# A change to a kernel

A Trainium2 kernel in Tile. Each change is traced through the code before it is run; then its result is given, and at the end why.

## The inputs

From the reference program:

~~~python
D_MODEL = 2048
BATCH = 1
SEQ = 256
DEPTH = 1
HEAD_DIM = 64
N_Q_HEADS = (D_MODEL // 2) // HEAD_DIM
N_KV_HEADS = N_Q_HEADS // 4
GROUP = N_Q_HEADS // N_KV_HEADS
ATTN_WIDTH = N_Q_HEADS * HEAD_DIM
KV_WIDTH = N_KV_HEADS * HEAD_DIM
CONV_WIDTH = D_MODEL // 2
CONV_K = 3
WINDOW = 128
BLOCK = 128
ROPE_THETA = 500000.0
ROT_DIM = HEAD_DIM // 4
D_FF = ((8 * D_MODEL // 3 + 255) // 256) * 256
RMS_EPS = 1e-6
ATTN_SCALE = HEAD_DIM ** -0.5
NEG_INF = -1e30
IN_WIDTHS = (CONV_WIDTH, CONV_WIDTH, CONV_WIDTH, ATTN_WIDTH, KV_WIDTH, KV_WIDTH, D_MODEL, D_MODEL)
IN_SPLITS = tuple(int(s) for s in np.cumsum(IN_WIDTHS)[:-1])
IN_TOTAL = int(sum(IN_WIDTHS))
kernel_name = "hybrid_macaron_conv_swa_gated"
_drawn_inputs = setup_inputs
def setup_inputs(seed: int = 0) -> dict:
    key = jax.random.key(seed)
    ks = jax.random.split(key, 18)
    f32 = jnp.float32
    def w(k, shape, fan_in):
        return jax.random.normal(k, shape, f32) * (fan_in ** -0.5)
    def gain(k, n):
        return 1.0 + 0.02 * jax.random.normal(k, (DEPTH, n), f32)
    return {
        "x": jax.random.normal(ks[0], (BATCH, SEQ, D_MODEL), f32),
        "g_ffn1": gain(ks[1], D_MODEL),
        "w_gu1": w(ks[2], (DEPTH, D_MODEL, 2 * D_FF), D_MODEL),
        "w_down1": w(ks[3], (DEPTH, D_FF, D_MODEL), D_FF),
        "g_mix": gain(ks[4], D_MODEL),
        "w_in": w(ks[5], (DEPTH, D_MODEL, IN_TOTAL), D_MODEL),
        "conv_w": w(ks[6], (DEPTH, CONV_K, CONV_WIDTH), CONV_K),
        "q_norm_g": gain(ks[7], HEAD_DIM),
        "k_norm_g": gain(ks[8], HEAD_DIM),
        "sinks": 0.5 * jax.random.normal(ks[9], (DEPTH, N_Q_HEADS), f32),
        "w_out_conv": w(ks[10], (DEPTH, CONV_WIDTH, D_MODEL), CONV_WIDTH),
        "w_out_attn": w(ks[11], (DEPTH, ATTN_WIDTH, D_MODEL), ATTN_WIDTH),
        "w_o": w(ks[12], (DEPTH, D_MODEL, D_MODEL), D_MODEL),
        "g_ffn2": gain(ks[13], D_MODEL),
        "w_gu2": w(ks[14], (DEPTH, D_MODEL, 2 * D_FF), D_MODEL),
        "w_down2": w(ks[15], (DEPTH, D_FF, D_MODEL), D_FF),
    }
def setup_inputs(seed=0):
    import zlib
    import numpy as np
    out = dict(_drawn_inputs(seed))
    spreads = {}
    factors = {'g_ffn1': 5.321,
     'g_mix': 3.378,
     'q_norm_g': 101.589,
     'k_norm_g': 38.704,
     'sinks': 64.0,
     'g_ffn2': 23.92}
    for name, (base, spread) in spreads.items():
        noise = np.random.default_rng([zlib.crc32(name.encode()), seed]).standard_normal(out[name].shape)
        drawn = base * np.exp(spread * noise) if base else spread * noise
        out[name] = __import__('jax').numpy.asarray(drawn.astype(out[name].dtype))
    for name, factor in factors.items():
        out[name] = (out[name] * factor).astype(out[name].dtype)
    return out
~~~

## The kernel

This version passes the check below. Parts that the changes do not touch are left out, as marked.

~~~python
from contextlib import ExitStack
import numpy as np
import concourse.bacc as bacc
import concourse.bass as bass
import concourse.tile as tile
from concourse import mybir
from concourse._compat import with_exitstack
from concourse.bass_utils import run_bass_kernel_spmd
from concourse.masks import make_identity
F32 = mybir.dt.float32
F32R = mybir.dt.float32r
AF = mybir.ActivationFunctionType
ALU = mybir.AluOpType
AX = mybir.AxisListType
PSUM = bass.MemoryType.PSUM
P = 128
D = 2048
S = 256
# ... lines 19 to 25 stand in the diff
GRP = NQ // NKV
CW = 1024
NC8 = CW // P
CK = 3
ROT = 16
THETA = 500000.0
EPS = 1e-6
NEG = -1e30
SCALE = HD ** -0.5
NCH = 512
UKT = NCH // P
ND = D // NCH
# ... lines 38 to 43 stand in the diff
def hybrid_layer(ctx: ExitStack, tc: tile.TileContext, a: dict, out: bass.AP):
    nc = tc.nc
    const = ctx.enter_context(tc.tile_pool(name="const", bufs=1))
    keep = ctx.enter_context(tc.tile_pool(name="keep", bufs=1))
    wraw = ctx.enter_context(tc.tile_pool(name="wraw", bufs=BUFS))
    wsplit = ctx.enter_context(tc.tile_pool(name="wsplit", bufs=BUFS))
    work = ctx.enter_context(tc.tile_pool(name="work", bufs=2))
    small = ctx.enter_context(tc.tile_pool(name="small", bufs=2))
    ps_mm = ctx.enter_context(tc.tile_pool(name="ps_mm", bufs=2, space=PSUM))
    ps_t = ctx.enter_context(tc.tile_pool(name="ps_t", bufs=2, space=PSUM))
    ps_a = ctx.enter_context(tc.tile_pool(name="ps_a", bufs=1, space=PSUM))
    gains = const.tile([P, 3, NKD], F32, name="gains")
    nc.scalar.dma_start(gains, a["gains"])
    x_res = keep.tile([P, TB, D], F32, name="x_res")
    convw = const.tile([P, NC8, CK], F32, name="convw")
    qkg = const.tile([P, 2, HD], F32, name="qkg")
    sinks = const.tile([P, NQ], F32, name="sinks")
    rope = const.tile([P, TB, 2, ROT // 2], F32, name="rope")
    warm = const.tile([P, 1], F32, name="warm")
    nc.vector.memset(warm, 0.0)
    nc.scalar.activation(warm, warm, AF.Silu)
# ... lines 65 to 68 left out
    wake = ps_t.tile([P, NCH], F32, tag="tr", name="wake")
    for _ in range(WAKE):
# ... lines 71 to 81 left out
    def split(dst, src):
        nc.scalar.copy(dst[0], src)
        nc.vector.tensor_tensor(dst[1], src, dst[0].bitcast(F32), op=ALU.subtract)
    def halves(cat, k0, k1):
        return cat[:, k0:k1, 0], cat[:, k0:k1, 1]
    def transpose4(srcs, name):
        pt = ps_t.tile([P, 2, S], F32, tag="tr", name=name)
        for j in range(2):
            for t in range(TB):
                nc.tensor.transpose(
                    pt[:, j, t * P:(t + 1) * P], srcs[t][:, j * P:(j + 1) * P], ident
                )
        return pt
    pending, posts = [], []
    def run(queue, n=1):
        for _ in range(min(n, len(queue))):
            queue.pop(0)()
    class Feed:
        def __init__(self):
# ... lines 101 to 114 stand in the diff
            while self.fetched < min(upto, len(self.groups)):
                g = self.fetched
                self.fetched += 1
                dram, c0, ws, hook = self.groups[g]
                raw = wraw.tile([P, RAW], F32, tag="raw", name="raw")
                o = 0
                for w in ws:
                    nc.sync.dma_start(raw[:, o:o + w], dram[:, o:o + w])
                    if hook:
# ... lines 124 to 141 stand in the diff
    feed = Feed()
    def by_token(x, kts, name, step, apart=False, hold=posts):
        if apart:
            ps = [ps_a.tile([P, NCH], F32, tag=tag, name=name) for tag in ("sc", "po")]
        else:
            both = ps_mm.tile([P, TB, NCH], F32, tag="mm", name=name)
# ... lines 148 to 154 stand in the diff
                for j in range(nk):
                    k = k0 + j
                    js = slice(j * NCH, (j + 1) * NCH)
                    nc.tensor.matmul(ps[t], x[:, k, 0, ts], hi[:, js], start=k == 0, stop=False)
                    nc.tensor.matmul(ps[t], x[:, k, 0, ts], lo[:, js], start=False, stop=False)
                    nc.tensor.matmul(ps[t], x[:, k, 1, ts], hi[:, js], start=False, stop=k == kts - 1)
            k0 += nk
            run(pending)
        hold.append(lambda: step(ps))
    def by_column(x, kts, name, *steps):
# ... lines 165 to 171 stand in the diff
                    o = (2 * (k - k0) + b) * P
                    whi, wlo = hi[:, o:o + P], lo[:, o:o + P]
                    both = x[:, k].rearrange("p h s -> p (h s)")
                    last = k == kts - 1
                    if last:
                        nc.tensor.matmul(ps[:, b, :S], wlo, x[:, k, 0], start=False, stop=False)
                    nc.tensor.matmul(ps[:, b], whi, both, start=k == 0, stop=last)
                    if not last:
                        nc.tensor.matmul(ps[:, b, :S], wlo, x[:, k, 0], start=False, stop=False)
            k0 += nk
            run(pending)
        box = []
        def fold():
            t = work.tile([P, 2, S], F32, tag="fold", name=f"{name}_t")
            nc.scalar.copy(t, ps[:, :, S:])
            s = work.tile([P, 2, S], F32, tag="sum", name=f"{name}_s", bufs=4)
            nc.vector.tensor_tensor(s, ps[:, :, :S], t, op=ALU.add)
            box.append(s)
            steps[0](s)
        posts.append(fold)
        posts.extend(lambda f=f: f(box[0]) for f in steps[1:])
    def rsqrt(v, shape, name):
        y = small.tile(shape, F32, name=f"{name}_y")
        t = small.tile(shape, F32, name=f"{name}_t")
        nc.scalar.activation(y, v, AF.Sqrt)
        nc.vector.reciprocal(y, y)
        nc.vector.tensor_tensor(t, y, y, op=ALU.mult)
        nc.vector.tensor_tensor(t, t, v, op=ALU.mult)
        nc.vector.tensor_scalar(t, t, -0.5, 1.5, op0=ALU.mult, op1=ALU.add)
        nc.vector.tensor_tensor(y, y, t, op=ALU.mult)
        return y
# ... lines 203 to 208 stand in the diff
            g = gains[:, self.which, k:k + 1]
            nc.scalar.activation(self.h[:, k, 0], src, AF.Copy, scale=g)
            nc.vector.scalar_tensor_tensor(
                self.h[:, k, 1], src, g, self.h[:, k, 0].bitcast(F32), op0=ALU.mult, op1=ALU.subtract
            )
        def scaled(self, s, engine=nc.vector):
            assert self.spread_done
            engine.tensor_tensor(
                s, s, self.rows.unsqueeze(1).broadcast_to([P, 2, S]), op=ALU.mult
            )
        def finish(self, ssq):
            v = small.tile([P, TB], F32, name="var")
            nc.vector.tensor_scalar(v, ssq, 1.0 / D, EPS, op0=ALU.mult, op1=ALU.add)
            self.rstd = rsqrt(v, [P, TB], "rs")
            self.diag = small.tile([P, TB, P], F32, name="diag", bufs=1)
            for t in range(TB):
                nc.vector.tensor_scalar(self.diag[:, t], ident, self.rstd[:, t:t + 1], None, op0=ALU.mult)
        def spread(self):
            pt = ps_t.tile([P, 2, S], F32, tag="tr", name="spread")
            for t in range(TB):
# ... lines 229 to 234 stand in the diff
            self.dram = xT
            self.xT = pool.tile([P, NKD, S], F32, name="xT")
# ... lines 237 to 246 stand in the diff
            dst = self.pool.tile([P, 4, S], F32, tag="sq", name="sq", bufs=2) if c else self.acc
            nc.scalar.activation(dst, x, AF.Square)
            if c:
                nc.gpsimd.tensor_tensor(self.acc, self.acc, dst, op=ALU.add)
        def sums(self):
            nc.vector.tensor_tensor(self.acc[:, :2], self.acc[:, :2], self.acc[:, 2:], op=ALU.add)
            nc.vector.tensor_tensor(self.acc[:, 0], self.acc[:, 0], self.acc[:, 1], op=ALU.add)
        def total(self):
            pt = ps_t.tile([P, TB], F32, tag="tr", name="ssq")
            for t in range(TB):
                nc.tensor.matmul(
                    pt[:, t:t + 1], self.acc[:, 0, t * P:(t + 1) * P], ones[:, :1], start=True, stop=True
                )
            self.finish(pt)
    class NormOfTokens(Norm):
        def __init__(self, which):
            super().__init__(which)
            self.ssq = small.tile([P, TB, ND], F32, name="ssq")
        def stats(self, n):
            for t in range(TB):
                junk = work.tile([P, NCH], F32, tag="fold", name="junk")
                nc.scalar.activation(
                    junk, x_res[:, t, n * NCH:(n + 1) * NCH], AF.Square,
                    accum_out=self.ssq[:, t, n:n + 1],
                )
        def total(self):
            ssq = small.tile([P, TB], F32, name="ssqs")
            nc.vector.tensor_reduce(ssq, self.ssq, axis=AX.X, op=ALU.add)
            self.finish(ssq)
        def turn(self, c):
            col = c * 2 * P
            pt = transpose4([x_res[:, t, col:col + 2 * P] for t in range(TB)], "xt")
            for j in range(2):
                self.part(2 * c + j, pt[:, j])
    def add_ffn(w_gu, w_down, first=None):
# ... lines 282 to 293 stand in the diff
    def add_mixer():
        for n in range(3):
            feed.add(a["w_qkv"][n], NKD * NCH)
        for n in range(NC8 + NC8 // 2):
            feed.add(a["w_mix"][n], NKD * 2 * P)
        for c in range(NKD // 2):
            for b, w in enumerate((a["w_oc"], a["w_oa"])):
                feed.add(a["w_mix"][NC8 + NC8 // 2 + 2 * c + b], NKD * 2 * P)
# ... lines 302 to 342 stand in the diff
                    cols = slice(n * NCH, (n + 1) * NCH)
                    for t in range(TB):
                        xs = x_res[:, t, cols]
                        nc.vector.scalar_tensor_tensor(xs, ps[t], 0.5, xs, op0=ALU.mult, op1=ALU.add)
                        if final:
                            nc.sync.dma_start(out_rows[t * P:(t + 1) * P, cols], xs)
                    if after and last:
                        after(n)
                by_token(act, units * UKT, "dn", add, apart=final and n == ND - 1)
    box = {}
    def into(which):
        def after(n):
            if n == 0:
                box[which] = NormOfTokens(which)
# ... lines 357 to 371 stand in the diff
            cols = slice(n * NCH, (n + 1) * NCH)
            nc.sync.dma_start(x_res[:, :, cols], a["x"][:, cols].rearrange("(t p) d -> p t d", p=P))
        def fetch_consts():
# ... lines 375 to 381 stand in the diff
        QW = TB * NH * HD
        qall = mix.tile([P, 3, QW], F32, tag="mA", name="qall")
        qk = qall[:, 0].rearrange("p (t h d) -> p t h d", t=TB, h=NH)
        qn = qall[:, 1].rearrange("p (t h d) -> p t h d", t=TB, h=NH)
        qT = qall[:, 2].rearrange("p (i s) -> p i s", s=S)
        qk_ssq = mix.tile([P, TB, NH], F32, name="qk_ssq")
        v_sb = mix.tile([P, TB, NKV * HD], F32, name="v_sb")
        for c in range(3):
            w = NCH if c < 2 else NKV * HD
            h0, nh = c * 8, w // HD
            def take(ps, c=c, w=w, h0=h0, nh=nh):
                for t in range(TB):
                    r = norm2.rstd[:, t:t + 1]
                    nc.scalar.activation(
                        qk[:, t, h0:h0 + nh].rearrange("p h d -> p (h d)"), ps[t][:, :w], AF.Copy, scale=r
                    )
                    if c == 2:
                        nc.scalar.activation(v_sb[:, t], ps[t][:, w:], AF.Copy, scale=r)
            by_token(norm2.h, NKD, "qkv", take)
        HR = ROT // 2
        def qk_stats(t):
            nc.scalar.activation(qn[:, t], qk[:, t], AF.Square)
            nc.vector.tensor_reduce(qk_ssq[:, t], qn[:, t], axis=AX.X, op=ALU.add)
        def qk_rstd():
            nc.vector.tensor_scalar(qk_ssq, qk_ssq, 1.0 / HD, EPS, op0=ALU.mult, op1=ALU.add)
            box["q_rs"] = rsqrt(qk_ssq, [P, TB, NH], "qrs")
            for t in range(TB):
                qk_norm(t)
                qk_rope(t)
        def qk_norm(t):
            nc.gpsimd.tensor_tensor(
                qk[:, t], qk[:, t], box["q_rs"][:, t].unsqueeze(2).broadcast_to([P, NH, HD]), op=ALU.mult
            )
            for b, (h0, h1) in enumerate(((0, NQ), (NQ, NH))):
                nc.gpsimd.tensor_tensor(
                    qn[:, t, h0:h1], qk[:, t, h0:h1],
                    qkg[:, b].unsqueeze(1).broadcast_to([P, h1 - h0, HD]), op=ALU.mult,
                )
        def qk_rope(t):
            cos = rope[:, t, 0].unsqueeze(1).broadcast_to([P, NH, HR])
            sin = rope[:, t, 1].unsqueeze(1).broadcast_to([P, NH, HR])
            x1, x2 = qn[:, t, :, :HR], qn[:, t, :, HR:ROT]
            ra = qk[:, t].rearrange("p h (z d) -> p z h d", d=HR)
            nc.gpsimd.tensor_tensor(ra[:, 0], x1, cos, op=ALU.mult)
            nc.gpsimd.tensor_tensor(ra[:, 1], x2, sin, op=ALU.mult)
            nc.gpsimd.tensor_tensor(ra[:, 2], x2, cos, op=ALU.mult)
            nc.gpsimd.tensor_tensor(ra[:, 3], x1, sin, op=ALU.mult)
            nc.gpsimd.tensor_tensor(x1, ra[:, 0], ra[:, 1], op=ALU.subtract)
            nc.gpsimd.tensor_tensor(x2, ra[:, 2], ra[:, 3], op=ALU.add)
        def turn_q(i):
            pt = transpose4(
                [qn[:, t, 4 * i:4 * i + 4].rearrange("p h d -> p (h d)") for t in range(TB)], "qp"
            )
            nc.scalar.copy(qT[:, 2 * i:2 * i + 2], pt)
        todo = [[lambda t=t: qk_stats(t)] for t in range(TB)] + [[qk_rstd]] + [[]] * REST
        todo += [[lambda i=i: turn_q(i)] for i in (4, 0, 1, 2, 3)]
        y = mix.tile([P, NC8, 2, S], F32R, name="y")
        class Attend:
            def __init__(self, n, h):
                self.n, self.h, self.KB = n, h, n + 1
            def scores(self, b):
                n, h, K = self.n, self.h, self.KB * P
                i, half = divmod(h, 2)
                rows = slice(half * HD, (half + 1) * HD)
                per = GRP // self.KB
                if b == 0:
                    self.pr = mix.tile([P, GRP, K], F32, tag="pr", name="pr", bufs=2)
                sc = ps_a.tile([P, per, K], F32, tag="sc", name="sc")
                for j in range(per):
                    nc.tensor.matmul(
                        sc[:, j], qT[rows, i * GRP + b * per + j, n * P:(n + 1) * P],
                        qT[rows, NQ // 2 + i, :K], start=True, stop=True,
# ... lines 454 to 481 left out
            def turn(self):
                self.pT = []
                for b in range(self.KB):
                    pt = ps_t.tile([P, GRP, P], F32, tag="tr", name="pp")
                    for j in range(GRP):
                        nc.tensor.transpose(pt[:, j], self.pr[:, j, b * P:(b + 1) * P], ident)
                    pT = work.tile([P, GRP * P], F32, tag="pT", name="pT", bufs=4)
                    nc.scalar.copy(pT, pt.rearrange("p j q -> p (j q)"))
                    self.pT.append(pT)
            def values(self):
                n, h = self.n, self.h
                i, half = divmod(h, 2)
                if half == 0:
                    box["po"] = ps_a.tile([P, GRP * P], F32, tag="po", name="po")
                po = box["po"]
                for b in range(self.KB):
                    nc.tensor.matmul(
                        po[half * HD:(half + 1) * HD], v_sb[:, n - self.KB + 1 + b, h * HD:(h + 1) * HD],
                        self.pT[b], start=(b == 0), stop=(b == self.KB - 1),
                    )
                if half == 1:
                    qs = slice(n * P, (n + 1) * P)
                    split([y[:, i * GRP:(i + 1) * GRP, z, qs] for z in range(2)],
                          po.rearrange("p (j q) -> p j q", q=P))
        slot = len(todo)
        for n in range(TB):
            for h in range(NKV):
                u = Attend(n, h)
                steps = [lambda u=u, b=b: u.scores(b) for b in range(u.KB)] + [u.peak, u.softmax]
                steps += [lambda: None] * 2 + [u.turn, lambda: None, u.values]
                for z, f in enumerate(steps):
                    while slot + z >= len(todo):
                        todo.append([])
                    todo[slot + z].append(f)
                slot += 3
        queue_all = [lambda fs=fs: [f() for f in fs] for fs in todo]
        uT = mix.tile([P, NC8, S + CK - 1], F32, name="uT")
        nc.vector.memset(uT[:, :, :CK - 1], 0.0)
        cv = mix.tile([P, NC8, 2, S], F32R, name="cv")
        for c in range(NC8):
            def gate(s, c=c):
                norm2.scaled(s, nc.gpsimd)
                nc.gpsimd.tensor_tensor(uT[:, c, CK - 1:], s[:, 0], s[:, 1], op=ALU.mult)
                if c == 0:
                    pending.extend(queue_all)
            by_column(norm2.h, NKD, "xc", gate)
        for c in range(NC8 // 2):
            conv = []
            def taps(s, j, c=c, conv=conv):
                if j == 0:
                    norm2.scaled(s)
                    conv.append(work.tile([P, 2, S], F32, tag="fold", name="conv"))
                ct, k = conv[0], 2 * c + j
                nc.vector.tensor_scalar(ct[:, j], uT[:, k, 0:S], convw[:, k, 0:1], None, op0=ALU.mult)
                for z in range(1, CK):
                    nc.vector.scalar_tensor_tensor(
                        ct[:, j], uT[:, k, z:z + S], convw[:, k, z:z + 1], ct[:, j],
                        op0=ALU.mult, op1=ALU.add,
                    )
            def merge(s, c=c, conv=conv):
                nc.vector.tensor_tensor(s, s, conv[0], op=ALU.mult)
            def parts(s, c=c):
                split(halves(cv, 2 * c, 2 * c + 2), s)
            by_column(norm2.h, NKD, "bg", lambda s, f=taps: f(s, 0), lambda s, f=taps: f(s, 1), merge, parts)
        m = None
        for c in range(NKD // 2):
            part = []
            for act in (cv, y):
                def sigmoid(s):
                    nc.scalar.activation(s, s, AF.Sigmoid)
                by_column(norm2.h, NKD, "gate", norm2.scaled, sigmoid, part.append)
                if act is y and c == 0:
                    run(pending, len(pending))
                    m = mix.tile([P, NKD, 2, S], F32R, tag="mA", name="m")
                def weigh(s, part=part):
                    nc.vector.tensor_tensor(s, s, part[-1], op=ALU.mult)
                    part[-1] = s
                    if len(part) == 2:
                        nc.vector.tensor_tensor(s, s, part[0], op=ALU.add)
                def parts(s, c=c):
                    split(halves(m, 2 * c, 2 * c + 2), s)
                by_column(act, NC8, "yo", weigh, *((parts,) if act is y else ()))
        after = into(2)
        for n in range(ND):
            def add(ps, n=n):
                for t in range(TB):
                    xs = x_res[:, t, n * NCH:(n + 1) * NCH]
                    nc.vector.tensor_tensor(xs, ps[t], xs, op=ALU.add)
# ... lines 570 to 577 stand in the diff
    w = w.reshape(k // P, P, -1, NCH).transpose(2, 1, 0, 3)
    return np.ascontiguousarray(w).reshape(-1, P, k // P * NCH)
def _column_blocks(w):
    k = w.shape[0]
    w = w.reshape(k // P, P, -1, 2 * P).transpose(2, 1, 0, 3)
    return np.ascontiguousarray(w).reshape(-1, P, k // P * 2 * P)
def _layout(inputs):
    f = {n: np.asarray(v) for n, v in inputs.items()}
    arr = {"x": f["x"][0]}
# ... lines 587 to 595 stand in the diff
    q0 = 3 * CW
    g0 = q0 + NQ * HD + 2 * NKV * HD
    w_in = f["w_in"][0]
    arr["w_qkv"] = _token_blocks(w_in[:, np.concatenate([q0 + heads, np.arange(q0 + NQ * HD, g0)])])
    cols = [pair(0, 2 * CW, CW), np.arange(CW, 2 * CW)]
    for n in range(0, D, 2 * P):
        cols += [np.arange(g0 + n, g0 + n + 2 * P), np.arange(g0 + D + n, g0 + D + n + 2 * P)]
    arr["w_mix"] = _column_blocks(w_in[:, np.concatenate(cols)])
    arr["w_oc"] = _column_blocks(f["w_out_conv"][0])
    arr["w_oa"] = _column_blocks(f["w_out_attn"][0][heads])
    arr["w_o"] = _token_blocks(f["w_o"][0])
    arr["gains"] = np.ascontiguousarray(
        np.stack([f[g][0] for g in ("g_ffn1", "g_mix", "g_ffn2")]).reshape(3, NKD, P).transpose(2, 0, 1)
    )
    arr["convw"] = np.ascontiguousarray(f["conv_w"][0].reshape(CK, NC8, P).transpose(2, 1, 0))
    qkg = np.concatenate([f["q_norm_g"], f["k_norm_g"]])
    arr["qkg"] = np.ascontiguousarray(np.broadcast_to(qkg, (P, 2, HD)))
    arr["sinks"] = np.ascontiguousarray(np.broadcast_to(f["sinks"], (P, NQ)))
    f32 = np.float32
    inv = f32(1.0) / (f32(THETA) ** (np.arange(0, ROT, 2, dtype=f32) / f32(ROT)))
    ang = np.arange(S, dtype=f32)[:, None] * inv[None, :]
    rope = np.stack([np.cos(ang), np.sin(ang)], axis=1).astype(f32)
    arr["rope"] = np.ascontiguousarray(rope.reshape(TB, P, 2, ROT // 2).transpose(1, 0, 2, 3))
    return arr
def kernel(**inputs):
# ... lines 621 to 626 left out
    out = nc.dram_tensor("out_x", (S, D), F32, kind="ExternalOutput").ap()
# ... lines 628 to 631 left out
    return r.results[0]["out_x"].reshape(1, S, D)
~~~

## The check

Each version is built for the chip and then run in the instruction-level simulator with its race detector on. The run must end, and the outputs must be finite and agree with the reference within bounds. A version can fail by a data race, a semaphore race, a deadlock, NaN or inf, wrong values, a read of memory that it has not written, or a refusal by the build. The simulator fills memory that was never written with NaN and refuses most reads of bytes that still belong to an earlier tile. Tile gives a tile its slot at its first write; tiles of one tag take their slots in the order in which the code first writes them, while other ready work may be reordered; a deadlock over slots is found when the kernel is built.

## Change 1, to the kernel above

~~~diff
--- before.py
+++ after.py
@@ -19,7 +19,9 @@
 TB = S // P
 NKD = D // P
 DFF = 5632
-UNITS = (6, 5)
+UNITS = (4, 4, 3)
+PAIRS = NKD // 2
+PLAN = "sppspspp"
 HD = 64
 NQ = 16
 NKV = 4
@@ -38,6 +40,7 @@
 RAW = 4 * NCH
 SUB = 2 * NCH
 BUFS = 3
+MORE = 2
 WAKE = 8
 REST = 7
 @with_exitstack
@@ -101,14 +104,22 @@
             self.groups, self.parts = [], []
             self.fetched = self.split = self.taken = 0
             self.raw, self.ready = {}, {}
-        def add(self, dram, width, cuts=None, on_fetch=None, on_split=None):
+            self.pool = None
+            self.homes = []
+        def add(self, dram, width, cuts=None, on_fetch=None, on_split=None, plan=None):
             for c0 in range(0, width, RAW):
                 n = min(RAW, width - c0)
                 g, o, ws, whole = len(self.groups), 0, [], not cuts
+                if plan and plan[c0 // RAW] == "s":
+                    for form in "ud":
+                        self.parts.append((g, 0, SUB, c0, None, form))
+                    self.parts.append((g, SUB, SUB, c0, None, "r"))
+                    self.parts.append((g, 0, NCH, c0, None, "r"))
+                    o = n
                 while o < n:
                     w = cuts.pop(0) if cuts else min(SUB, n - o)
                     ws.append(w)
-                    self.parts.append((g, o, w, c0 + o, on_split))
+                    self.parts.append((g, o, w, c0 + o, on_split, "p" if plan else ""))
                     o += w
                 self.groups.append((dram[:, c0:c0 + n], c0, [n] if whole else ws, on_fetch))
         def fetch(self, upto):
@@ -124,18 +135,40 @@
                         hook(c0 + o, w)
                     o += w
                 self.raw[g] = raw
+        def sums(self, raw):
+            b = raw.rearrange("p (b n) -> p b n", n=NCH)
+            u = self.u = self.pool.tile([P, 4, NCH], F32, tag="u", name="u")
+            nc.vector.tensor_tensor(u[:, :2], b[:, 0:4:3], b[:, 1:2].broadcast_to([P, 2, NCH]), op=ALU.add)
+            nc.vector.tensor_tensor(u[:, 2], u[:, 0], b[:, 3], op=ALU.add)
+            nc.vector.tensor_tensor(u[:, 3], u[:, 2], b[:, 2], op=ALU.add)
         def take(self):
-            while self.split < min(self.taken + BUFS, len(self.parts)):
+            if self.homes and self.taken:
+                self.homes.pop(0)
+            while self.split < len(self.parts):
                 i = self.split
+                g, o, w, col, hook, form = self.parts[i]
+                own = [h for h in self.homes if h is wsplit]
+                if len(own) < BUFS:
+                    home = wsplit
+                elif form and self.pool and len(self.homes) - len(own) < MORE:
+                    home = self.pool
+                else:
+                    break
                 self.split += 1
-                g, o, w, col, hook = self.parts[i]
+                self.homes.append(home)
                 self.fetch(g + BUFS)
-                hi = wsplit.tile([P, SUB], F32R, tag="hi", name="hi")
-                lo = wsplit.tile([P, SUB], F32R, tag="lo", name="lo")
-                split((hi[:, :w], lo[:, :w]), self.raw[g][:, o:o + w])
+                hi = home.tile([P, SUB], F32R, tag="hi", name="hi", bufs=BUFS if home is wsplit else MORE)
+                lo = home.tile([P, SUB], F32R, tag="lo", name="lo", bufs=BUFS if home is wsplit else MORE)
+                src = self.raw[g][:, o:o + w]
+                if form == "u":
+                    self.sums(self.raw[g])
+                if form in ("u", "d"):
+                    z = 2 * (form == "d")
+                    src = self.u[:, z:z + 2].rearrange("p b n -> p (b n)")
+                split((hi[:, :w], lo[:, :w]), src)
                 if hook:
                     hook(col, w)
-                self.ready[i] = hi, lo, w
+                self.ready[i] = hi, lo, w, col
             self.taken += 1
             run(posts, 1 if len(posts) < 5 else 3)
             return self.ready.pop(self.taken - 1)
@@ -148,7 +181,7 @@
             ps = [both[:, t] for t in range(TB)]
         k0 = 0
         while k0 < kts:
-            hi, lo, w = feed.take()
+            hi, lo, w, _ = feed.take()
             nk = w // NCH
             for t in range(TB):
                 ts = slice(t * P, (t + 1) * P)
@@ -165,7 +198,7 @@
         ps = ps_mm.tile([P, 2, NCH], F32, tag="mm", name=name)
         k0 = 0
         while k0 < kts:
-            hi, lo, w = feed.take()
+            hi, lo, w, _ = feed.take()
             nk = w // (2 * P)
             for k in range(k0, k0 + nk):
                 for b in range(2):
@@ -203,6 +236,7 @@
     class Norm:
         def __init__(self, which):
             self.which = which
+            self.spread_done, self.forms, self.turned = False, {}, 0
             self.h = keep.tile([P, NKD, 2, S], F32R, tag="h", name=f"h{which}")
             self.rows = keep.tile([P, S], F32, tag="rows", name=f"rows{which}")
         def part(self, k, src):
@@ -229,6 +263,22 @@
                 nc.tensor.matmul(pt[:, 0, t * P:(t + 1) * P], ones, self.diag[:, t], start=True, stop=True)
             nc.scalar.copy(self.rows, pt[:, 0])
             self.spread_done = True
+        def turn_into_forms(self, p, pool):
+            k = 2 * p
+            h = self.h[:, k:k + 2]
+            t = pool.tile([P, 2, S], F32, tag="rn", name="rn")
+            nc.vector.tensor_tensor(t, h[:, :, 0].bitcast(F32), h[:, :, 1].bitcast(F32), op=ALU.add)
+            nc.vector.tensor_tensor(t, t, self.rows.unsqueeze(1).broadcast_to([P, 2, S]), op=ALU.mult)
+            if PLAN[p] == "s":
+                f = pool.tile([P, 3, P], F32, tag="rf", name="rf")
+                a11, a21, a12, a22 = t[:, 0, :P], t[:, 0, P:], t[:, 1, :P], t[:, 1, P:]
+                nc.vector.tensor_tensor(f[:, 0], a22, a21, op=ALU.subtract)
+                nc.vector.tensor_tensor(a21, a11, a21, op=ALU.subtract)
+                nc.vector.scalar_tensor_tensor(f[:, 1], a21, -1.0, a22, op0=ALU.mult, op1=ALU.subtract)
+                nc.vector.tensor_tensor(f[:, 2], a12, f[:, 1], op=ALU.add)
+                self.forms[p] = pool.tile([P, 2, 3, P], F32R, tag=f"forms{p}", name=f"forms{p}")
+                split((self.forms[p][:, 0], self.forms[p][:, 1]), f)
+            split((h[:, :, 0], h[:, :, 1]), t)
     class NormOfColumns(Norm):
         def __init__(self, which, xT, pool):
             super().__init__(which)
@@ -237,10 +287,11 @@
             self.pool = pool
             self.acc = pool.tile([P, 4, S], F32, name="acc")
         def fetch(self, col, w):
-            ks = slice(col // NCH, (col + w) // NCH)
-            nc.sync.dma_start(self.xT[:, ks], self.dram[:, ks])
+            ks = slice(-(-col // SUB), -(-(col + w) // SUB))
+            if ks.start < ks.stop:
+                nc.sync.dma_start(self.xT[:, ks], self.dram[:, ks])
         def parts(self, col, w):
-            for k in range(col // NCH, (col + w) // NCH):
+            for k in range(-(-col // SUB), -(-(col + w) // SUB)):
                 self.part(k, self.xT[:, k])
         def stats(self, c):
             x = self.xT[:, 4 * c:4 * c + 4]
@@ -282,12 +333,11 @@
         u0 = 0
         for units in UNITS:
             for u in range(u0, u0 + units):
-                for z in range(2):
-                    hooks = {}
-                    if first and u == 0 and z == 0:
-                        cuts = [k * NCH for k in (1, 1, 1, 1, 2, 2, 2, 2, 2, 2)]
-                        hooks = dict(cuts=cuts, on_fetch=first.fetch, on_split=first.parts)
-                    feed.add(w_gu[2 * u + z], NKD * NCH, **hooks)
+                hooks = dict(plan=PLAN if u else None)
+                if first and u == 0:
+                    cuts = [NCH, NCH] + [SUB] * 7
+                    hooks = dict(cuts=cuts, on_fetch=first.fetch, on_split=first.parts)
+                feed.add(w_gu[u], NKD * SUB, **hooks)
             for n in range(ND):
                 feed.add(w_down[n, :, u0 * UKT * NCH:(u0 + units) * UKT * NCH], units * UKT * NCH)
             u0 += units
@@ -302,41 +352,130 @@
                 feed.add(w[c], NC8 * 2 * P)
         for n in range(ND):
             feed.add(a["w_o"][n], NKD * NCH)
-    def ffn(norm, fpool, first=None, after=None, late=(), out_rows=None):
+    class Unit:
+        def __init__(self, norm, fpool, late_pool):
+            self.norm, self.fpool, self.pool = norm, fpool, late_pool
+            self.begun = set()
+            self.banks = {}
+        def bank(self, name):
+            if name in ("a0", "a1", "b0", "b1"):
+                if name[0] not in self.banks:
+                    self.banks[name[0]] = ps_mm.tile([P, 2, NCH], F32, tag="mm", name="gu")
+                return self.banks[name[0]][:, int(name[1])]
+            if name not in self.banks:
+                pool, tag = dict(p1=(ps_t, "tr"), p6=(ps_t, "tr"), p5=(ps_a, "sc"), p7=(ps_a, "po"))[name]
+                self.banks[name] = pool.tile([P, NCH], F32, tag=tag, name=name)
+            return self.banks[name]
+        def product(self, name, x, hi, lo, last):
+            ps = self.bank(name)
+            nc.tensor.matmul(ps, x[0], hi, start=name not in self.begun, stop=False)
+            nc.tensor.matmul(ps, x[0], lo, start=False, stop=False)
+            nc.tensor.matmul(ps, x[1], hi, start=False, stop=last)
+            self.begun.add(name)
+        def act_part(self, k, t):
+            return [self.norm.h[:, k, z, t * P:(t + 1) * P] for z in range(2)]
+        def plain(self, hi, lo, w, col, last):
+            for c in range(0, w, NCH):
+                k, z = divmod((col + c) // NCH, 2)
+                for t in range(TB):
+                    self.product("ab"[t] + str(z), self.act_part(k, t), hi[:, c:c + NCH], lo[:, c:c + NCH], last)
+        def seven(self, p, last):
+            f = self.norm.forms[p]
+            x = {"p5": [f[:, z, 0] for z in range(2)], "p6": [f[:, z, 1] for z in range(2)],
+                 "a1": [f[:, z, 2] for z in range(2)], "p7": self.act_part(2 * p, 1),
+                 "b0": self.act_part(2 * p + 1, 1), "a0": self.act_part(2 * p + 1, 0),
+                 "p1": self.act_part(2 * p, 0)}
+            for names in (("p5", "p7"), ("p6", "b0"), ("a0", "a1"), ("p1",)):
+                hi, lo, _, _ = feed.take()
+                for j, name in enumerate(names):
+                    js = slice(j * NCH, (j + 1) * NCH)
+                    self.product(name, x[name], hi[:, js], lo[:, js], last and name[0] == "p")
+                run(pending)
+        def gather(self):
+            self.g = self.fpool.tile([P, TB, NCH], F32, tag="g", name="g", bufs=2)
+            self.v = self.pool.tile([P, TB, NCH], F32, tag="v", name="v")
+            g, v, b = self.g, self.v, self.banks
+            nc.scalar.copy(g[:, 0], b["p1"])
+            nc.vector.tensor_tensor(g[:, 1], g[:, 0], b["p6"], op=ALU.add)
+            nc.vector.tensor_tensor(v[:, 0], g[:, 1], b["p5"], op=ALU.add)
+            nc.vector.tensor_tensor(g[:, 1], g[:, 1], b["p7"], op=ALU.add)
+            nc.vector.tensor_tensor(v[:, 1], g[:, 1], b["p5"], op=ALU.add)
+        def combine(self):
+            g, v, a, b = self.g, self.v, self.banks["a"], self.banks["b"]
+            nc.vector.tensor_tensor(g[:, 1], g[:, 1], b[:, 0], op=ALU.add)
+            nc.vector.tensor_tensor(v[:, 1], b[:, 1], v[:, 1], op=ALU.subtract)
+            nc.vector.tensor_tensor(g[:, 0], g[:, 0], a[:, 0], op=ALU.add)
+            nc.vector.tensor_tensor(v[:, 0], a[:, 1], v[:, 0], op=ALU.subtract)
+            nc.scalar.activation(g, g, AF.Silu)
+            posts.append(lambda: nc.vector.tensor_tensor(g, g, v, op=ALU.mult))
+        def direct(self):
+            g = self.g = self.fpool.tile([P, TB, NCH], F32, tag="g", name="g", bufs=2)
+            for t in range(TB):
+                nc.scalar.activation(
+                    g[:, t], self.banks["ab"[t]][:, 0], AF.Silu, scale=self.norm.rstd[:, t:t + 1]
+                )
+            for t in range(TB):
+                nc.vector.scalar_tensor_tensor(
+                    g[:, t], self.banks["ab"[t]][:, 1], self.norm.rstd[:, t:t + 1], g[:, t],
+                    op0=ALU.mult, op1=ALU.mult,
+                )
+        def turns(self, act, k):
+            def turn(j):
+                pt = transpose4([self.g[:, t, 2 * P * j:2 * P * (j + 1)] for t in range(TB)], "at")
+                posts.append(lambda: split(halves(act, k + 2 * j, k + 2 * j + 2), pt))
+            return [lambda j=j: turn(j) for j in range(UKT // 2)]
+    def ffn(norm, fpool, open_late, first=None, after=None, late=(), out_rows=None):
+        late_pool = None if first else open_late()
+        n_unit = 0
         for i, units in enumerate(UNITS):
             last = i == len(UNITS) - 1
             act = fpool.tile([P, max(UNITS) * UKT, 2, S], F32R, tag="act", name="act")
+            turns = []
             for u in range(units):
-                kept = {}
-                def gate(ps, kept=kept):
-                    sg = kept["sg"] = fpool.tile([P, TB, NCH], F32, tag="sg", name="sg", bufs=2)
-                    for t in range(TB):
-                        nc.scalar.activation(sg[:, t], ps[t], AF.Silu, scale=norm.rstd[:, t:t + 1])
-                def up(ps, u=u, act=act, kept=kept):
-                    sg = kept["sg"]
-                    for t in range(TB):
-                        nc.vector.scalar_tensor_tensor(
-                            sg[:, t], ps[t], norm.rstd[:, t:t + 1], sg[:, t], op0=ALU.mult, op1=ALU.mult
-                        )
-                    for j in range(UKT // 2):
-                        def turn(j=j):
-                            k = u * UKT + 2 * j
-                            pt = transpose4([sg[:, t, 2 * P * j:2 * P * (j + 1)] for t in range(TB)], "at")
-                            posts.append(lambda: split(halves(act, k, k + 2), pt))
-                        pending.append(turn)
-                if first and i == 0 and u == 0:
-                    held = []
-                    by_token(norm.h, NKD, "gu", gate, hold=held)
-                    first()
-                    by_token(norm.h, NKD, "gu", up, hold=held)
-                    run(pending, len(pending))
-                    posts.extend(held)
+                unit = Unit(norm, fpool, late_pool)
+                if n_unit == 0:
+                    end = NKD * SUB
+                    if first:
+                        first()
+                    col = w = 0
+                    while col + w < end:
+                        hi, lo, w, col = feed.take()
+                        unit.plain(hi, lo, w, col, col + w == end)
+                        run(pending)
+                        if first and col + w == end - 2 * SUB:
+                            late_pool = unit.pool = open_late()
+                        if norm.spread_done and late_pool and 2 * (norm.turned + 1) * SUB <= col + w:
+                            norm.turn_into_forms(norm.turned, late_pool)
+                            norm.turned += 1
                     run(posts, len(posts))
+                    unit.direct()
                 else:
-                    by_token(norm.h, NKD, "gu", gate)
-                    by_token(norm.h, NKD, "gu", up)
+                    for p in range(PAIRS):
+                        if norm.turned <= p:
+                            norm.turn_into_forms(norm.turned, late_pool)
+                            norm.turned += 1
+                        if PLAN[p] == "s":
+                            unit.seven(p, "s" not in PLAN[p + 1:])
+                            if "s" not in PLAN[p + 1:]:
+                                unit.gather()
+                            continue
+                        for j in range(2):
+                            hi, lo, w, col = feed.take()
+                            unit.plain(hi, lo, w, col, p == PAIRS - 1 and j == 1)
+                            run(pending)
+                            if norm.turned < PAIRS:
+                                norm.turn_into_forms(norm.turned, late_pool)
+                                norm.turned += 1
+                            if p == PAIRS - 1 and j == 0:
+                                run(turns, len(turns))
+                    run(posts, len(posts))
+                    unit.combine()
+                run(turns, len(turns))
+                turns = unit.turns(act, u * UKT)
+                n_unit += 1
                 if late:
                     late.pop(0)()
+            pending.extend([lambda: None] * 2 + turns)
             for n in range(ND):
                 final = out_rows is not None and last
                 def add(ps, n=n, last=last, final=final):
@@ -357,15 +496,19 @@
             nm = box[which]
             pending.extend((lambda: None, lambda: nm.turn(2 * n), lambda: nm.turn(2 * n + 1)))
             if n == ND - 1:
-                pending.extend((nm.total, *([lambda: None, nm.spread] if which == 1 else [])))
+                pending.extend((nm.total, lambda: None, nm.spread))
             posts.insert(0, lambda: nm.stats(n))
         return after
-    with tc.tile_pool(name="ffn1", bufs=1) as fpool:
-        norm1 = NormOfColumns(0, a["xT"], fpool)
+    with tc.tile_pool(name="ffn1", bufs=1) as fpool, ExitStack() as early, ExitStack() as later:
+        def open_late():
+            early.close()
+            feed.pool = later.enter_context(tc.tile_pool(name="late1", bufs=1))
+            return feed.pool
+        norm1 = NormOfColumns(0, a["xT"], early.enter_context(tc.tile_pool(name="early", bufs=1)))
         add_ffn(a["w_gu1"], a["w_down1"], norm1)
         def start1():
             pending.extend(lambda c=c: norm1.stats(c) for c in range(4))
-            pending.extend((lambda: None, norm1.sums, norm1.total))
+            pending.extend((lambda: None, norm1.sums, norm1.total, lambda: None, norm1.spread))
         add_mixer()
         add_ffn(a["w_gu2"], a["w_down2"])
         def fetch_x(n):
@@ -375,7 +518,8 @@
             for dst, name in ((convw, "convw"), (qkg, "qkg"), (sinks, "sinks"), (rope, "rope")):
                 nc.sync.dma_start(dst, a[name])
         late = [lambda n=n: fetch_x(n) for n in range(ND)] + [fetch_consts]
-        ffn(norm1, fpool, start1, into(1), late)
+        ffn(norm1, fpool, open_late, start1, into(1), late)
+        feed.pool = None
     norm2 = box[1]
     with tc.tile_pool(name="mix", bufs=1) as mix:
         NH = NQ + NKV
@@ -570,8 +714,11 @@
                 after(n)
             by_token(m, NKD, "o", add)
     norm3 = box[2]
-    with tc.tile_pool(name="ffn2", bufs=1) as fpool:
-        ffn(norm3, fpool, out_rows=out)
+    with tc.tile_pool(name="ffn2", bufs=1) as fpool, ExitStack() as later:
+        def open_late():
+            feed.pool = later.enter_context(tc.tile_pool(name="late2", bufs=1))
+            return feed.pool
+        ffn(norm3, fpool, open_late, out_rows=out)
         run(posts, len(posts))
 def _token_blocks(w):
     k = w.shape[0]
@@ -587,9 +734,10 @@
     arr["xT"] = np.ascontiguousarray(f["x"][0].T.reshape(NKD, P, S).transpose(1, 0, 2))
     def pair(c0, c1, width):
         return np.concatenate([np.r_[c0 + c:c0 + c + P, c1 + c:c1 + c + P] for c in range(0, width, P)])
-    gu = np.concatenate([z + np.arange(c, c + NCH) for c in range(0, DFF, NCH) for z in (0, DFF)])
     for i in (1, 2):
-        arr[f"w_gu{i}"] = _token_blocks(f[f"w_gu{i}"][0][:, gu])
+        arr[f"w_gu{i}"] = np.ascontiguousarray(
+            f[f"w_gu{i}"][0].reshape(NKD, P, 2, -1, NCH).transpose(3, 1, 0, 2, 4)
+        ).reshape(-1, P, NKD * SUB)
         arr[f"w_down{i}"] = _token_blocks(f[f"w_down{i}"][0])
     order = np.array([(2 * i + half) * GRP + j for i in range(NKV // 2) for j in range(GRP) for half in range(2)])
     heads = (order[:, None] * HD + np.arange(HD)).reshape(-1)
~~~

### Trace

1. Hunks in order.
 - Constants: `UNITS` becomes (4, 4, 3); `PAIRS` = 8, `PLAN` and `MORE` = 2 are new.
 - `Feed.add` and `Feed.take`: parts carry a form; `hi`/`lo` may live in `feed.pool`; new tag `u`; the tuple gains `col`.
 - `by_token`/`by_column`: unpack four values.
 - `Norm`: `turn_into_forms`, tags `rn`, `rf`, `forms{p}`.
 - `NormOfColumns.fetch` and `.parts`: indices in SUB instead of NCH.
 - `add_ffn`: one feed of NKD * SUB = 16384 columns per unit, cuts for the first.
 - `Unit`: all eight PSUM banks by name; `ffn` is rewritten and calls `first()` before the loop.
 - `into`, `start1`: `spread` is queued for every norm; pools `early` and `late`.
 - `_layout`: gate and up blocks interleaved per k.

2. PSUM. `ps_mm` has two slots of [P,2,512] fp32, 4 KiB or two banks each: four banks. `tr` takes two; `sc` and `po` one each: eight in all. `seven` uses a, b (both mm slots), p1 and p6 (both `tr` slots), p5 and p7. Does a transpose ask for `tr` while p1 and p6 are open? The last "s" of "sppspspp" is index 5, where `unit.gather()` is emitted. The previous unit's `turns` run only at `p == PAIRS - 1 and j == 0`. The first unit has 17 takes (16384 columns, one SUB cut in two), enough to empty its pending list. No slot cycle is visible. Each name has its own bank, so `start=name not in self.begun` clears only its own bank, as the Trainium skill's PSUM page requires of an accumulation group.

3. SBUF in the ffn phase, bytes per partition: keep 16384 + 32768 + 1024 = 50176; wraw 3*8192 = 24576; wsplit 3*8192 = 24576; work 4096 + 8192 + 8192 = 20480; act 32768 and g 8192. Late: u 8192, v 4096, hi and lo 16384, rn 2048, rf 1536, forms 3*3072 = 9216, together 41472. The sum is 202240. The SBUF page gives about 208 KiB, leaving about 10,600. The printed const and small tiles (gains, qkg, convw, rope, two or three 512-byte squares, diag 1024, small vectors) come to a few KiB, so what is printed fits.

4. Cuts for the first unit. `[NCH, NCH] + [SUB] * 7` sums to 8192. Group 0 (2048 columns) takes 512, 512, 1024; groups 1 to 3 take two SUBs each, exhausting the list; groups 4 to 7 have `whole` true, with two parts each. Part numbers: group 0 is 0–2, group 1 is 3–4, group 2 is 5–6, group 3 is 7–8. One group covers 2048/1024 = 2 values of k.

5. The x hooks. `ks = slice(-(-col // SUB), -(-(col + w) // SUB))`: col 0, w 512 gives k 0; col 512 gives 1:1, skipped; col 1024 gives k 1. Group g therefore brings xT[:, 2g:2g+2]. `parts` uses the same bounds, so h[:, k] is split at the part where k starts, before `plain` reads it. This agrees.

6. How far has the fetch gone at each take? `take` allows three `wsplit` homes, and form "" permits no other home. After take t, parts 0 to t+1 are split. `self.fetch(g + BUFS)` fetches groups below g+3.
 - Take 1: last part 2, g 0, groups 0–2, k 0–5.
 - Take 2: part 3, g 1, groups 0–3, k 0–7.
 - Take 3: part 4, g 1, still groups 0–3, k 0–7.
 - Take 4: part 5, g 2, group 4, k 8–9.
 - Take 6: part 7, g 3, group 5, k 10–11.

7. Who reads xT besides `parts`? `start1` puts `norm1.stats(c) for c in range(4)` at the front of `pending`, and `stats` reads `self.xT[:, 4 * c:4 * c + 4]`. The old `ffn` ran `by_token(norm.h, NKD, "gu", gate, hold=held)` before `first()`, so the whole gate feed, and with it every xT DMA, had been emitted. The new loop calls `first()` and then, per take, `unit.plain(...)` and `run(pending)`, which pops one entry. Does each statistic find its columns?
 - After take 1: stats(0), k 0–3. Written.
 - After take 2: stats(1), k 4–7. Written.
 - After take 3: stats(2), k 8–11. Step 6 gives k 0–7 only.
 - After take 4: stats(3), k 12–15. Only k 0–9 have been issued.

8. Can something else save this? `pending` starts as `[]` and `add_ffn`/`add_mixer` put nothing in it, so no leading entry delays the list. In the printed code xT is written only by `nc.sync.dma_start(self.xT[:, ks], self.dram[:, ks])` in the hook; it is not memset. Tile derives dependencies from the order in which accesses are traced, so a DMA traced later becomes a write after the read, and the Square of stats(2) cannot wait for it. xT belongs to the new `early` pool and its slot is already held, so columns 8 to 11 are bytes that this tile has not written. The Square activation reads them on every schedule.

9. Does `early.close()` hurt too? It comes when col + w = 14336, at take 15; the nine pending entries are gone after take 9. That closes. `sums` follows all four stats and `total` follows `sums`, so only the stats inputs are wrong.

10. `turn_into_forms` in the first unit waits for `2 * (norm.turned + 1) * SUB <= col + w`, that is, both k of the pair already multiplied; `direct` still scales the raw products by rstd. This is consistent. The `rows` it reads come from `spread`, gated by `spread_done`.

11. The second ffn: after take 1 the pending list is none, turn 6, turn 7, total, none, spread. k 12 is read at take 13, and `turn(6)` is emitted after take 2. Fine. The last unit's turns follow two empty entries; with units = 3, k 8 and 9 are split at take 4 and read at take 5, and k 10 and 11 at take 5 before take 6. Fine.

12. Raw and split slots: an "s" group's u, d and r parts come before the next group's, and `u` has one buffer whose two readers precede the next `sums`. `sums` reads only VectorE-legal SBUF operands. Nothing fails here.

13. Weighing. The certain fault is step 7: stats(2), then stats(3), read parts of xT whose loads are issued only at later takes. No slot cycle, space overflow or illegal operand was found that would stop the build earlier. The simulator fills unwritten memory with NaN, so NaN in the variance would be the consequence, but the read of unwritten bytes comes first. The forecast is a failure by a read of memory that was never written.

Verdict before the run: it reads memory that it has not written, or goes out of bounds (chance of passing: 4 in 100).

### Result

The version read memory that it had not written, or went out of bounds.

~~~text
RuntimeError: Attempt to read data for sbuf tensor xT_126 (id: 18) accessed memory that's uninitialized
~~~

## Trying a fix

Step 7 found it: `xT_126` is the `xT` tile, and `stats(2)`, then `stats(3)`, pop at takes 3 and 4. Their last columns are fetched at takes 6 and 10. Empty entries must delay both reads, yet leave `total` before take 15 closes `early`.

~~~diff
--- before.py
+++ after.py
@@ -508,5 +508,7 @@
         add_ffn(a["w_gu1"], a["w_down1"], norm1)
         def start1():
-            pending.extend(lambda c=c: norm1.stats(c) for c in range(4))
+            stats = [lambda c=c: norm1.stats(c) for c in range(4)]
+            idle = [lambda: None] * 3
+            pending.extend((*stats[:2], *idle, stats[2], *idle, stats[3]))
             pending.extend((lambda: None, norm1.sums, norm1.total, lambda: None, norm1.spread))
         add_mixer()
~~~

Statistics now pop at takes 1, 2, 6 and 10, each after its fetches are issued. `sums` follows at 12, `total` at 13 and `spread` at 15, just before `open_late`, so `acc` is finished and the conversions still start at take 15. There is no slack there. The seven-product signs work out on paper; the main risks are their rounding against the bounds, or a scheduling fault that the first one hid. Chance of passing: 80 in 100.

The patched version passed the check.

The run confirms that delaying the statistics to takes 1, 2, 6 and 10 removes the read of unwritten bytes, that the check finds no second fault behind it, and that rounding stayed within bounds; the patched version was not run on a chip. The patch cures the fault: each statistic now follows its loads. It keeps the whole change and gives up only the earlier places of `stats(2)`, `stats(3)` and the steps behind them, with `spread` now in the trip that closes `early`.

## Why change 1 failed

The deciding rule is that Tile derives waits from the order in which the accesses are traced, so a read traced before its load cannot wait for it; the message itself reports only that `xT` was read uninitialized. Before the change, `first()` came after the whole gate feed had been taken, so every load of `xT` was already issued when the first statistic was queued. A chip would be harmed too (not run): the variance would sum squares of leftover bytes.

The trace in hindsight. Steps 6 to 8 decided it: the fetch count per take, set against one pending entry per take, and step 8, which rules out a rescue by dependency tracking. The message confirms that `xT` was read unwritten, though it does not name the reading instruction. Step 3 leaned on const and small tiles that are partly left out; the patched version shows that the space suffices. Step 2's "No slot cycle is visible" is borne out by the same version building. The NaN variance in step 13 was not seen, because the refused read ended the run.

To carry over. When a change moves the point where deferred work is queued into a loop that also prefetches its inputs, tabulate per trip which loads have been issued against which slices the queued step reads.
